# A change to a kernel

A Trainium2 kernel in raw Bass. Each change is traced through the code before it is run; then its result is given, and at the end why.

## The inputs

From the reference program:

~~~python
D_MODEL = 1024
BATCH = 1
SEQ = 512
DEPTH = 2
N_MIXERS = 2
HEAD_DIM = 128
N_MAIN_HEADS = 12
N_MEM_HEADS = 4
N_MEM = 256
INNER = (N_MAIN_HEADS + N_MEM_HEADS) * HEAD_DIM
MAIN_W = N_MAIN_HEADS * HEAD_DIM
MEM_W = N_MEM_HEADS * HEAD_DIM
RET_KEY_DIM = HEAD_DIM // 2
BLOCK_Q = 128
RET_CHUNK = 128
ROPE_BASE = 10000.0
EPS = 1e-6
NEG = -1e30
FOX_IN = 3 * MAIN_W + N_MAIN_HEADS + MEM_W + INNER
RET_IN = 2 * N_MAIN_HEADS * RET_KEY_DIM + MAIN_W + MEM_W + INNER
N_FOX = len(range(0, DEPTH, N_MIXERS))
N_RET = len(range(1, DEPTH, N_MIXERS))
DEPTH_2 = 1
DILATED_PATTERNS = ((128, 1), (512, 4), (2048, 16))
N_GROUPS = len(DILATED_PATTERNS)
HEADS_PER_GROUP = 4
N_HEADS_A = N_GROUPS * HEADS_PER_GROUP
QKV_WIDTH = N_HEADS_A * HEAD_DIM
ATTN_OUT = HEADS_PER_GROUP * HEAD_DIM
CONV_DIM = D_MODEL
CONV_WIDTH = 31
D_FF = 2816
FFN_CONV_WIDTH = 3
N_BUCKETS = 32
MAX_DISTANCE = 2048
IN_WIDTH = 3 * QKV_WIDTH + 2 * CONV_DIM + 2 * D_MODEL
RMS_EPS = 1e-6
LN_EPS = 1e-5
def setup_inputs(seed=0):
    out = dict(first_inputs(seed))
    for name, value in second_inputs(seed + 1).items():
        if name != "x":
            out[name + "_2"] = value
    return out
def setup_inputs(seed=0):
    import zlib
    import numpy as np
    out = dict(_drawn_inputs(seed))
    spreads = {}
    factors = {'mem_norm_g': 8.0, 'b_gate_2': 8.0, 'conv_ln_b_2': 3.381, 'ffn_conv_b_2': 3.38}
    for name, (base, spread) in spreads.items():
        noise = np.random.default_rng([zlib.crc32(name.encode()), seed]).standard_normal(out[name].shape)
        drawn = base * np.exp(spread * noise) if base else spread * noise
        out[name] = __import__('jax').numpy.asarray(drawn.astype(out[name].dtype))
    for name, factor in factors.items():
        out[name] = (out[name] * factor).astype(out[name].dtype)
    return out
~~~

## The kernel

This version passes the check below. Parts that the changes do not touch are left out, as marked.

~~~python
from contextlib import ExitStack
from typing import NamedTuple
import concourse.bass as bass
import numpy as np
from concourse import mybir
F32 = mybir.dt.float32
F32R = mybir.dt.float32r
BF16 = mybir.dt.bfloat16
ALU = mybir.AluOpType
ACT = mybir.ActivationFunctionType
AX = mybir.AxisListType.X
P = 128
S = 512
D = 1024
KC = D // P
NT = S // P
# ... lines 17 to 25 left out
DK = P // 2
EPS = 1e-6
LN_EPS = 1e-5
NEG = -1e30
SCALE = float(P) ** -0.5
GROUPS = 3
JOINED = 4
CONV = 31
FFC = 3
D_FF = 2816
# ... lines 36 to 42 stand in the diff
RING = 4
HI_AHEAD, LO_AHEAD = 3, 2
class Phase(NamedTuple):
    B: int
    G: int
    nb: int
    ng: int
    def n(self, i, b):
        return i * self.nb + (self.B + b)
    def place(self, par, b):
        return par * self.nb + self.B + b
    def slot(self, par, b):
        return self.place(par, b) % RING
# ... lines 56 to 59 left out
def phases():
    out, B, G = {}, 0, 0
    for name, turns, nb, ng in (
        ("forget", 1, 1, 1), ("fox", HEADS, 4, 4), ("mem0", MEM_HEADS, 4, 4), ("wo0", KC // 2, 4, 2),
        ("ret", HEADS // 2, 6, 6), ("mem1", MEM_HEADS, 4, 4), ("wo1", KC // 2, 4, 2),
        ("glu", KC, 2, 2), ("dil", 1, 9 * JOINED, 9 * JOINED), ("mix", KC, 4, 4),
        ("out", KC // 2, 2, 2), ("up", FC, 2, 2), ("down", KC // 2, 6, 2)):
        out[name] = Phase(B, G, nb, ng)
        B += turns * nb
        G += turns * ng
    return out, B
V_NORM, V_FINAL, V_MEM, V_BGATE, V_DWB, V_LNG, V_LNB = 0, 16, 24, 32, 48, 56, 64
V_MPRE, V_MPOST, V_FPRE, V_FPOST, V_ROWS = 72, 80, 88, 96, 104
V_FINALPRE, V_HALFGATE, V_COLS = 104, 112, 128
def build(nc, t, out):
    PH, TOTAL = phases()
    order = list(PH)
    ctx = ExitStack()
    with ctx:
        def sb(name, shape, dt=F32, scope=ctx):
            return scope.enter_context(nc.sbuf_tensor(name, shape, dt))
        def pb(name):
            return ctx.enter_context(nc.psum_tensor(name, [P, 512], F32))
        def sem(name):
            return ctx.enter_context(nc.semaphore(name))
# ... lines 85 to 87 left out
        whi = [sb(f"whi{s}", [P, KC, P], F32R) for s in range(RING)]
        with ExitStack() as landing:
            wraw = [sb(f"wraw{s}", [P, KC, P], F32, landing) for s in range(RING)]
        wlo = [sb(f"wlo{s}", [P, KC, P], F32R) for s in range(RING)]
# ... lines 92 to 94 left out
        vec = sb("vec", [P, V_COLS])
        dwT = sb("dwT", [P, KC * CONV + 8])
# ... lines 97 to 106 left out
        with ExitStack() as begin:
# ... lines 108 to 110 left out
            dwrows = sb("dwrows", [CONV, D], F32, begin)
            ffrows = sb("ffrows", [2 * FC, 4, P], F32, begin)
# ... lines 113 to 141 left out
        with ExitStack() as two:
            C = sb("C", [P, KC, S], F32, two)
            Ah = sb("Ah", [P, JOINED, S], F32R, two)
            Al = sb("Al", [P, JOINED, S], F32R, two)
# ... lines 146 to 148 left out
            with ExitStack() as conv:
                cin = sb("cin", [P, KC, S + CONV - 1], F32, conv)
            with ExitStack() as norm:
                squares = sb("squares", [P, KC, S], F32, norm)
            Cl = sb("Cl", [P, KC, S], F32R, two)
            Ch = sb("Ch", [P, KC, S], F32R, two)
            with ExitStack() as dil:
                dq = [[sb(f"dq{a}{g}", [P, S], F32, dil) for g in range(GROUPS)] for a in range(2)]
                dk = [[sb(f"dk{a}{g}", [P, S], F32, dil) for g in range(GROUPS)] for a in range(2)]
                dv = [[sb(f"dv{a}{g}", [P, NT, P], F32, dil) for g in range(GROUPS)] for a in range(2)]
                dvT = sb("dvT", [P, S], F32, dil)
# ... lines 160 to 167 stand in the diff
                Gl = sb("Gl", [P, KC, S], F32R, mix)
                ya = sb("ya", [P, S], F32, mix)
                mixed = sb("mixed", [P, S], F32, mix)
        with ExitStack() as three:
            Y = sb("Y", [P, KC, S], F32, three)
            with ExitStack() as ending:
                otile = sb("otile", [P, NT, D], F32, ending)
            Fh = sb("Fh", [P, FC, S], F32R, three)
# ... lines 176 to 191 stand in the diff
            return bass.AP(b_dram.tensor, (g * JOINED + j) * GROUPS * REACH + g * REACH,
                           [[1, P], [1, 256 if g == 0 else S]])
        w_landed = [sem(f"w_landed{s}") for s in range(RING)]
        w_hi = sem("w_hi")
        w_lo = sem("w_lo")
        w_used = sem("w_used")
        evac = sem("evac")
        in_x, in_mem, in_vec, in_const = sem("in_x"), sem("in_mem"), sem("in_vec"), sem("in_const")
        in_rope, in_bucket, in_c, in_btab = sem("in_rope"), sem("in_bucket"), sem("in_c"), sem("in_btab")
        in_decay = [sem(f"in_decay{e}") for e in range(2)]
        act_turn, sp_turn = sem("act_turn"), sem("sp_turn")
        c_stored, b_stored = sem("c_stored"), sem("b_stored")
        dve_own, act_own = sem("dve_own"), sem("act_own")
        consts, rb_set = sem("consts"), sem("rb_set")
        turned0 = sem("turned0")
        taken0 = sem("taken0")
        mem_sq, mem_rms, mem_scaled, mem_turned, mem_hi, mem_lo = (sem(x) for x in ("mem_sq", "mem_rms", "mem_scaled", "mem_turned", "mem_hi", "mem_lo"))
        b_made, b_out, o_last = sem("b_made"), sem("b_out"), sem("o_last")
        h_hi, h_ready = sem("h_hi"), sem("h_ready")
        sq_ready, sq2_ready, acc_done = sem("sq_ready"), sem("sq2_ready"), sem("acc_done")
        stats, rms_ready, sq2_scaled = sem("stats"), sem("rms_ready"), sem("sq2_scaled")
        f_step, f_act, c_ready = sem("f_step"), sem("f_act"), sem("c_ready")
        scores, maxed, exped, normed = sem("scores"), sem("maxed"), sem("exped"), sem("normed")
        turned, probs_out, pv_done, o_done = sem("turned"), sem("probs_out"), sem("pv_done"), sem("o_done")
        v_turned, v_out, z_tanh, gated = sem("v_turned"), sem("v_out"), sem("z_tanh"), sem("gated")
        r_scores, r_decayed, r_pv, r_ob, r_ms, r_rms, r_out = (sem(x) for x in ("r_scores", "r_decayed", "r_pv", "r_ob", "r_ms", "r_rms", "r_out"))
        r_vturned, r_v, r_swap, r_roped, r_tanh, r_table = (sem(x) for x in ("r_vturned", "r_v", "r_swap", "r_roped", "r_tanh", "r_table"))
        g_tanh, g_in, g_conv = sem("g_tanh"), sem("g_in"), sem("g_conv")
        l_mean, l_centred, l_sq, l_var, l_rms, l_normed, l_tanh, l_gated, l_hi, l_lo = (sem(x) for x in (
            "l_mean", "l_centred", "l_sq", "l_var", "l_rms", "l_normed", "l_tanh", "l_gated", "l_hi", "l_lo"))
# ... lines 222 to 228 stand in the diff
        o_turned, o_act, o_dve, stored = sem("o_turned"), sem("o_act"), sem("o_dve"), sem("stored")
        def since(eng, s, value):
            if not isinstance(value, int) or value > 0:
                eng.wait_ge(s, value)
        def apart(eng, counter):
            eng.sem_inc(counter, 1)
        class Own:
            def __init__(self, eng, s):
                self.eng, self.s, self.base, self.k = eng, s, 0, 0
            def mark(self, ins):
                ins.then_inc(self.s, 1)
                self.k += 1
            def settle(self):
                self.eng.wait_ge(self.s, self.base + self.k)
            def turns(self, first, last, per, i):
                self.start = self.base + self.k
                self.base, self.k, self.per = self.start + (i - first) * per, 0, per
                self.end = self.start + (last - first) * per
# ... lines 247 to 257 left out
        QKV = GROUPS * JOINED * P
        GLU0, GATES0 = 3 * QKV, 3 * QKV + 2 * D
        def source(name, i, b):
# ... lines 261 to 264 left out
            if name in ("mem0", "mem1"):
# ... lines 266 to 269 left out
            if name in ("wo0", "wo1"):
# ... lines 271 to 274 left out
            if name == "glu":
                return w_win, i * P + (GLU0 + b * D), 0, 8
            if name == "dil":
                j, (g, c) = b // 9, divmod(b % 9, 3)
                return w_win, c * QKV + (g * JOINED + j) * P, 0, 8
            if name == "mix":
# ... lines 281 to 291 left out
        def rows_of(name, i, b, ahead):
            n = PH[name].n(i, b) + ahead
            if isinstance(n, int):
                of = next(x for x in reversed(order) if PH[x].B <= n)
                return source(of, *divmod(n - PH[of].B, PH[of].nb))[3]
            return 4 if name == "mix" and b + ahead == 3 else 8
# ... lines 298 to 301 left out
        def _(sp):
            def load(name, i, b, par=0):
# ... lines 304 to 308 left out
                sp.dma_start(wraw[s][:, 0:rows, :], w[:, row:row + rows, bass.ds(col, P)]).then_inc(w_landed[s], 16)
# ... lines 310 to 340 left out
        def _(pool):
            def split(name, i, b, par=0):
                ph = PH[name]
                n, s = ph.n(i, b) + LO_AHEAD, (ph.place(par, b) + LO_AHEAD) % RING
                if isinstance(n, int) and n >= TOTAL:
                    return
                r = rows_of(name, i, b, LO_AHEAD)
                pool.wait_ge(w_hi, n + 1)
                pool.tensor_tensor(wlo[s][:, 0:r, :], wraw[s][:, 0:r, :], whi[s][:, 0:r, :].bitcast(F32), ALU.subtract).then_inc(w_lo, 1)
# ... lines 350 to 359 left out
            for n in range(LO_AHEAD):
                pool.wait_ge(w_hi, n + 1)
                pool.tensor_tensor(wlo[n][:], wraw[n][:], whi[n][:].bitcast(F32), ALU.subtract).then_inc(w_lo, 1)
# ... lines 363 to 382 left out
            def ret_turn(i, par):
                for b in range(6):
                    split("ret", i, b, par)
                    if b in (3, 5):
                        e = b // 5
                        since(pool, r_decayed, 2 * i + (e - 1))
                        src = t["c_decay"][2 * i + e] if isinstance(i, int) else t["c_decay"][bass.ds(2 * i + e, 1)].rearrange("a p n -> (a p) n")
                        pool.dma_start(decay[e][:], src).then_inc(in_decay[e], 16)
            def biases(j):
                at = 0
                for g in range(GROUPS):
                    w = 256 if g == 0 else S
# ... lines 395 to 402 stand in the diff
                        for b in range(PH[name].nb):
                            split(name, h * pars + par, b, par)
            fox_turn(0)
            with pool.Fori(1, HEADS) as i:
                fox_turn(i)
            turns("mem0")
            turns("wo0")
            ret_turn(0, 0)
            ret_turn(1, 1)
# ... lines 412 to 428 stand in the diff
        @block.scalar
        def _(act):
            own = Own(act, act_own)
            f = act.activation
            def split(name, i, b, par=0):
                ph = PH[name]
                n, n0 = ph.n(i, b) + HI_AHEAD, ph.place(par, b) + HI_AHEAD
                if isinstance(n, int) and n >= TOTAL:
                    return
                s = n0 % RING
                act.wait_ge(w_landed[s], landed(ph, i, n0, par))
                r = rows_of(name, i, b, HI_AHEAD)
                since(act, w_used, n - (RING - 1))
                f(whi[s][:, 0:r, :], wraw[s][:, 0:r, :], ACT.Copy).then_inc(w_hi, 1)
            def landed(ph, i, n0, par):
                return (i - par) * (16 * ph.nb // RING) + 16 * (n0 // RING + 1)
            def rms_of(src, dst, k, ready=stats):
                act.wait_ge(ready, k)
                own.mark(f(src[:], src[:], ACT.Ln, bias=EPS))
                own.settle()
                f(dst[:], src[:], ACT.Exp, scale=-0.5).then_inc(rms_ready, 1)
            for x, row, rows in (("norm_g", V_NORM, 16), ("final_norm_g", V_FINAL, 8), ("mem_norm_g", V_MEM, 8),
                                 ("b_gate_2", V_BGATE, 16), ("conv_dw_b_2", V_DWB, 8), ("conv_ln_g_2", V_LNG, 8),
# ... lines 452 to 459 left out
            for n in range(HI_AHEAD):
                act.wait_ge(w_landed[n], 16)
                f(whi[n][:], wraw[n][:], ACT.Copy).then_inc(w_hi, 1)
# ... lines 463 to 466 left out
            for c in range(KC):
                act.wait_ge(x_done, c + 1)
                f(Hh[:, c, :], X[:, c, :], ACT.Identity, scale=vec[:, V_NORM + c:V_NORM + c + 1]).then_inc(h_hi, 1)
                since(act, start_sq_used, c - 1)
                f((sq, squared)[c % 2][:], X[:, c, :], ACT.Square).then_inc(start_sq, 1)
# ... lines 472 to 474 left out
            for a in range(MT):
                if a:
                    act.wait_ge(mem_sq, a)
                f(memsq[:], memin[:, a, :], ACT.Square, accum_out=small[:, 20 + a:21 + a]).then_inc(mem_sq, 1)
# ... lines 479 to 481 left out
            f(small[:, 24:26], small[:, 22:24], ACT.Exp, scale=-0.5).then_inc(mem_rms, 1)
            for c in range(KC):
                act.wait_ge(mem_turned, c + 1)
                f(Mh[:, c, :], A[c % 4][:, 0:NMEM], ACT.Identity, scale=vec[:, V_MEM + c:V_MEM + c + 1]).then_inc(mem_hi, 1)
# ... lines 486 to 490 left out
            f(c_hi, f_b, ACT.Copy, scale=-1.0).then_inc(c_ready, 1)
# ... lines 492 to 505 left out
            def z_and_v(name, i, u):
                act.wait_ge(evac, PH[name].g(i, 3) + 1)
                f(ztanh[:], z[0][:], ACT.Tanh, scale=0.5).then_inc(z_tanh, 1)
# ... lines 509 to 534 left out
            def ret_square(r):
# ... lines 536 to 538 left out
                f(osq, PV[:], ACT.Square).then_inc(r_ob, 1)
            def ret_rms(r, bank):
# ... lines 541 to 544 left out
                f(orms, bank[:], ACT.Exp, scale=-0.5).then_inc(r_rms, 1)
            def ret_swap(i, b):
                ph = PH["ret"]
                act.wait_ge(w_used, ph.n(i, b) + 1)
                src = proj[ph.bank(b)]
# ... lines 550 to 555 left out
            def ret_turn(i, before, par):
# ... lines 557 to 576 left out
                for e in range(2):
                    since(act, r_table, i * 2 + e)
                    f(ztanh[:], z[e][:], ACT.Tanh, scale=0.5).then_inc(r_tanh, 1)
            def wo_step(name, i, kk):
# ... lines 581 to 592 left out
                f(hc, xc, ACT.Identity, scale=col(V_NORM + 8 if L == 0 else V_FINALPRE)).then_inc(h_hi, 1)
                since(act, acc_done, c + KC * L)
                apart(act, act_turn)
                f(sq[:], xc, ACT.Square).then_inc(sq_ready, 1)
                if L == 1:
                    f(sq2[:], xc, ACT.Square, scale=col(V_FINAL)).then_inc(sq2_ready, 1)
# ... lines 599 to 637 left out
            f(rms1[:], VT[:], ACT.Exp, scale=-0.5).then_inc(rms_ready, 1)
            rms_of(VT, rms, 3)
            def glu_turn(i, par):
                split("glu", i, 0, par)
                split("glu", i, 1, par)
                act.wait_ge(evac, PH["glu"].g(i, 1) + 1)
                f(ctanh, cgate, ACT.Tanh, scale=0.5).then_inc(g_tanh, 1)
# ... lines 645 to 647 left out
            def d_exp(h, i):
                w = 2 * P * (i + 1) + (P if i == 0 else 2 * P)
                act.wait_ge(d_maxed, NT * h + i + 1)
# ... lines 651 to 659 left out
            def d_result(h):
                act.wait_ge(d_pv, NT * (h + 1))
                f(Ah[:, h, :], PV[:], ACT.Copy).then_inc(d_hi, 1)
# ... lines 663 to 665 left out
            def layer_norm(b):
# ... lines 667 to 671 left out
                if b == 3:
# ... lines 673 to 675 left out
                    f(acc[:], A[3][:], ACT.Exp, scale=-0.5).then_inc(l_rms, 1)
                if 4 <= b < 8:
                    for c in (2 * b - 8, 2 * b - 7):
# ... lines 679 to 682 left out
                        f(squares[:, c, :], C[:, c, :], ACT.Tanh, scale=0.5).then_inc(l_tanh, 1)
                if 5 <= b < 9:
                    for c in (2 * b - 10, 2 * b - 9):
                        act.wait_ge(l_gated, c + 1)
                        f(Ch[:, c, :], C[:, c, :], ACT.Copy, scale=0.5).then_inc(l_hi, 1)
# ... lines 688 to 703 left out
            def mix_tanh(i, b):
                act.wait_ge(evac, PH["mix"].g(i, b) + 1)
                base = V_HALFGATE + 8 * b
                col = vec[:, base + i:base + i + 1] if isinstance(i, int) else vec[:, bass.ds(i + base, 1)]
                apart(act, act_turn)
                f((ta, tc)[b][:], mg[:], ACT.Tanh, scale=0.5, bias=col).then_inc(m_tanh, 1)
            def mix_hi(i):
                act.wait_ge(m_mixed, i + 1)
                apart(act, act_turn)
                f(Gh[:, i, :] if isinstance(i, int) else Gh[:, bass.ds(i, 1), :].rearrange("p a n -> p (a n)"),
                  mixed[:], ACT.Copy, scale=0.5).then_inc(m_hi, 1)
            last = JOINED - 1
            d_vtok(last, 2)
            for b in range(3):
                d_exp(last, b)
                split("mix", 0, b)
# ... lines 720 to 725 left out
            split("mix", 0, 3)
            with act.Fori(1, KC) as i:
                split("mix", i, 0)
                mix_hi(i - 1)
                mix_tanh(i, 0)
                split("mix", i, 1)
                mix_tanh(i, 1)
                split("mix", i, 2)
                split("mix", i, 3)
            mix_hi(KC - 1)
            def post_square(name, c, k, gi):
# ... lines 737 to 740 left out
                f(sq[:], yc_, ACT.Square).then_inc(sq_ready, 1)
# ... lines 742 to 745 left out
                        split("out", i, b, par)
                        post_square("out", i * 2 + b, i * 2 + (2 * KC + b), PH["out"].g(i, b))
            rms_of(VT, rms, 4)
            for c in range(KC):
                act.wait_ge(x_done, KC + c + 1)
                f(Hh[:, c, :], X[:, c, :], ACT.Identity, scale=vec[:, V_FPRE + c:V_FPRE + c + 1]).then_inc(h_hi, 1)
                since(act, x_sq_used, c - 1)
                f((sq, sq2)[c % 2][:], X[:, c, :], ACT.Square).then_inc(x_sq, 1)
            rms_of(VT, rms, KC, x_sq_used)
            def taps_of(i, tap, b):
# ... lines 756 to 778 stand in the diff
                for par in range(2):
                    up_turn(h * 2 + par, True, par)
            up_turn(FC - 2, True, 0)
            up_turn(FC - 1, True, 1)
            up_last(FC - 1)
            def down_turn(i):
                for b in range(6):
                    split("down", i, b, i % 2)
                    if b % 3 == 2:
                        kk = b // 3
                        post_square("down", i * 2 + kk, i * 2 + (3 * KC + kk), PH["down"].g(i, kk))
# ... lines 790 to 792 left out
            for x in (0, 1, 2, 3, 6, 7):
                h, i = divmod(x, NT)
                act.wait_ge(o_turned, x + 1)
                f(otile[:, i, h * S:(h + 1) * S], piece[x][:], ACT.Copy).then_inc(o_act, 1)
        @block.vector
        def _(dve):
            own = Own(dve, dve_own)
            tt, ts, stt = dve.tensor_tensor, dve.tensor_scalar, dve.scalar_tensor_tensor
            def ch(x, c):
# ... lines 802 to 813 stand in the diff
            dve.tensor_copy(ones2[:], acc[0:2, 0:P])
            dve.wait_ge(turned0, 1)
            own.mark(dve.tensor_copy(vec[:, 0:V_ROWS], PV[:, 0:V_ROWS]))
            own.settle()
            tt(vec[:, V_FINALPRE:V_FINALPRE + 8], vec[:, V_FINAL:V_FINAL + 8], vec[:, V_MPRE:V_MPRE + 8], ALU.mult)
            ts(vec[:, V_HALFGATE:V_HALFGATE + 16], vec[:, V_BGATE:V_BGATE + 16], 0.5, None, ALU.mult).then_inc(taken0, 1)
            for step in range(KC + 1):
                if step < KC:
                    c = step
                    dve.wait_ge(turned0, 2 + c)
                    dve.tensor_copy(X[:, c, :], A[c % 4][:]).then_inc(x_done, 1)
                if step:
                    c = step - 1
                    dve.wait_ge(h_hi, c + 1)
                    stt(Hl[:, c, :], X[:, c, :], vec[:, V_NORM + c:V_NORM + c + 1], Hh[:, c, :].bitcast(F32),
                        ALU.mult, ALU.subtract).then_inc(h_ready, 1)
# ... lines 830 to 833 left out
            for a in range(MT):
                ts(memin[:, a, :], memin[:, a, :], small[:, 24 + a:25 + a], None, ALU.mult).then_inc(mem_scaled, 1)
            for c in range(KC):
                dve.wait_ge(mem_hi, c + 1)
                stt(Ml[:, c, :], A[c % 4][:, 0:NMEM], vec[:, V_MEM + c:V_MEM + c + 1], Mh[:, c, :].bitcast(F32),
                    ALU.mult, ALU.subtract).then_inc(mem_lo, 1)
            for x in range(4):
                dve.wait_ge(b_made, x + 1)
                dve.tensor_copy(bias_rows[:, x * 480:(x + 1) * 480], A[x][0:HEADS, 0:480]).then_inc(b_out, 1)
            dve.wait_ge(evac, 1)
            dve.wait_ge(in_vec, 16 * 12)
            own.mark(ts(f_x, f_x, forget_b, None, ALU.add))
            own.settle()
            own.mark(ts(f_a, f_x, -1.0, None, ALU.mult))
            dve.memset(f_one, 1.0).then_inc(f_step, 1)
            own.settle()
            tt(f_a, f_a, f_x, ALU.min).then_inc(f_step, 1)
            own.mark(ts(f_x, f_x, 0.0, None, ALU.min))
            own.settle()
            dve.wait_ge(f_act, 2)
            tt(f_a, f_x, f_a, ALU.subtract).then_inc(f_step, 1)
            dve.wait_ge(f_step, 3)
            dve.tensor_tensor_scan(f_b, f_one, f_a, 0.0, ALU.mult, ALU.add).then_inc(f_step, 1)
            dve.wait_ge(c_ready, 1)
            dve.wait_ge(b_stored, 16)
            stt(c_lo, f_b, -1.0, c_hi.bitcast(F32), ALU.mult, ALU.subtract).then_inc(c_ready, 1)
            dve.wait_ge(turned0, 2 + KC)
            ts(dwT[:, 0:KC * CONV], PV[:, 0:KC * CONV], 0.5, None, ALU.mult)
            dve.tensor_copy(ffT[:], PV[:, 256:256 + 8 * FC]).then_inc(taken0, 1)
            def softmax(u, widths, at):
# ... lines 864 to 868 left out
                ts(negmax, tops, -1.0, None, ALU.mult).then_inc(maxed, 1)
# ... lines 870 to 878 left out
            def gate_of(u):
                dve.wait_ge(z_tanh, u + 1)
                stt(gate[0][:], ztanh[:], 1.0, z[0][:], ALU.add, ALU.mult).then_inc(gated, 1)
            def head_out(u, head, last=False):
                dve.wait_ge(pv_done, u + 1)
                dve.wait_ge(gated, u + 1)
                stt(ob[:], PV[:], 0.5, gate[0][:], ALU.mult, ALU.mult).then_inc(o_done, 1)
# ... lines 886 to 893 left out
            def softmax_turn(name, i, u, before, head):
# ... lines 895 to 900 left out
                stt(q[:] if name == "fox" else qm, proj[ph.bank(0)][:], SCALE, rms[:], ALU.mult, ALU.mult).then_inc(evac, 1)
# ... lines 902 to 933 left out
            def ret_out(r, e):
# ... lines 935 to 941 left out
                tt(ch(Ol, r), ob[:], ch(Oh, r).bitcast(F32), ALU.subtract).then_inc(r_out, 1)
            def rope(i, b, dst):
# ... lines 944 to 946 left out
                tt(dst[:], proj[ph.bank(b)][:], rcos[:], ALU.mult).then_inc(evac, 1)
# ... lines 948 to 950 left out
                tt(dst[:], dst[:], swapped, ALU.add).then_inc(r_roped, 1)
            def ret_turn(i, before):
# ... lines 953 to 972 left out
                for e in range(2):
                    dve.wait_ge(r_tanh, i * 2 + (e + 1))
                    stt(gate[e][:], ztanh[:], 1.0, z[e][:], ALU.add, ALU.mult).then_inc(r_table, 1)
            def wo_step(name, i, kk):
# ... lines 977 to 984 left out
                tt(ch(X, c), ch(X, c), proj[ph.bank(kk)][:], ALU.add).then_inc(evac, 1)
                dve.wait_ge(h_hi, c + (KC * (L + 1) + 1))
                stt(ch(Hl, c), ch(X, c), col(V_NORM + 8 if L == 0 else V_FINALPRE), ch(Hh, c).bitcast(F32),
                    ALU.mult, ALU.subtract).then_inc(h_ready, 1)
# ... lines 989 to 998 left out
                else:
                    dve.wait_ge(acc_done, c + KC * L)
                    tt(acc[:], acc[:], sq[:], ALU.add).then_inc(acc_done, 1)
# ... lines 1002 to 1011 left out
            with dve.Fori(2, HEADS) as i:
                own.turns(2, HEADS, 4, i)
# ... lines 1014 to 1016 left out
            with dve.Fori(1, MEM_HEADS) as i:
                own.turns(1, MEM_HEADS, 4, i)
# ... lines 1019 to 1025 left out
            own.mark(tt(rcos[:], rcos[:], rms[:], ALU.mult))
            own.mark(tt(rsin[:], rsin[:], rms[:], ALU.mult))
            own.settle()
            ret_turn(0, False)
            ret_turn(1, True)
            with dve.Fori(1, HEADS // 4) as h:
                own.turns(1, HEADS // 4, 16, h)
# ... lines 1033 to 1036 left out
            softmax_turn("mem1", 0, u, "ret", 0)
            with dve.Fori(1, MEM_HEADS) as i:
                own.turns(1, MEM_HEADS, 4, i)
                softmax_turn("mem1", i, i + u, "mem", i + (HEADS - 1))
            own.after()
            wo_turn("wo1", 0, HEADS + 2 * MEM_HEADS)
            with dve.Fori(1, KC // 2) as i:
                own.turns(1, KC // 2, 2, i)
                wo_turn("wo1", i, 0)
            own.after()
            dve.wait_ge(rms_ready, 3)
            own.mark(tt(acc2[:], acc2[:], rms1[:], ALU.mult))
            own.settle()
            tt(acc2[:], acc2[:], rms1[:], ALU.mult).then_inc(sq2_scaled, 1)
            dve.wait_ge(rms_ready, 4)
            own.mark(tt(rms[:], rms[:], rms1[:], ALU.mult))
            own.settle()
# ... lines 1054 to 1068 stand in the diff
                            ins.then_inc(g_conv, 1)
                        yield
            conv = convolution()
# ... lines 1072 to 1090 stand in the diff
                dve.wait_ge(g_in, c + 1)
            def d_soft(h, i):
                a = h % 2
                w0, w = (P if i == 0 else 2 * P), P * (i + 1)
                dve.wait_ge(d_scores, NT * h + i + 1)
                dve.wait_ge(in_btab, 16 * GROUPS * (h + 1))
                since(dve, d_turned, NT * h + i)
                for g, (at, wide, off) in enumerate(((0, w0, 0), (w0, w, 256), (w0 + w, w, 256 + S))):
                    ins = dve.tensor_tensor_reduce(dS[:, at:at + wide], A[g][:, 0:wide], btab[:, off:off + wide], 1.0, -3e38,
                                                   ALU.add, ALU.max, tops[:, g:g + 1])
                own.mark(ins)
                own.settle()
                own.mark(dve.reduce_max(rinv[:, 1:2], tops[:, 0:GROUPS], AX))
                own.settle()
                ts(negmax[:, 0:1], rinv[:, 1:2], -1.0, None, ALU.mult).then_inc(d_maxed, 1)
            def d_norm(h, i):
                w0, w = (P if i == 0 else 2 * P), P * (i + 1)
                dve.wait_ge(d_exped, NT * h + i + 1)
                own.mark(dve.reciprocal(rinv[:, 0:1], rowsum[:, 0:1]))
                own.settle()
                ts(dS[:, 0:w0 + 2 * w], dS[:, 0:w0 + 2 * w], rinv[:, 0:1], None, ALU.mult).then_inc(d_normed, 1)
            def d_result(h):
                dve.wait_ge(d_hi, h + 1)
                tt(Al[:, h, :], PV[:], Ah[:, h, :].bitcast(F32), ALU.subtract).then_inc(d_lo, 1)
            def layer_norm(b):
                if b == 1:
                    dve.wait_ge(l_mean, 1)
                    for c in range(KC):
                        tt(C[:, c, :], C[:, c, :], A[3][:], ALU.subtract).then_inc(l_centred, 1)
                if 4 <= b < 8:
                    dve.wait_ge(l_rms, 1)
                    for c in (2 * b - 8, 2 * b - 7):
                        tt(C[:, c, :], C[:, c, :], acc[:], ALU.mult).then_inc(l_normed, 1)
                if 5 <= b < 9:
                    for c in (2 * b - 10, 2 * b - 9):
                        dve.wait_ge(l_tanh, c + 1)
                        stt(C[:, c, :], squares[:, c, :], 1.0, C[:, c, :], ALU.add, ALU.mult).then_inc(l_gated, 1)
                if 6 <= b:
                    for c in (2 * b - 12, 2 * b - 11):
                        dve.wait_ge(l_hi, c + 1)
                        stt(Cl[:, c, :], C[:, c, :], 0.5, Ch[:, c, :].bitcast(F32), ALU.mult, ALU.subtract).then_inc(l_lo, 1)
            ph = PH["dil"]
            for h in range(JOINED):
                for b in range(9):
                    g, c = divmod(b, 3)
                    nb = 9 * h + b
                    arrived("dil", 0, nb)
                    src = proj[ph.bank(nb)][:]
                    if c == 0:
                        stt(dq[h % 2][g][:], src, SCALE, rms[:], ALU.mult, ALU.mult).then_inc(evac, 1)
                    elif c == 1:
                        tt(dk[h % 2][g][:, ::-1], src, rms[:], ALU.mult).then_inc(evac, 1)
# ... lines 1143 to 1154 stand in the diff
                        layer_norm(b)
# ... lines 1156 to 1162 stand in the diff
                arrived("mix", i, b)
                tt(mg[:], proj[PH["mix"].bank(b)][:], rms[:], ALU.mult).then_inc(evac, 1)
            def mix_norm(i):
                col = vec[:, V_FINAL + i:V_FINAL + i + 1] if isinstance(i, int) else vec[:, bass.ds(i + V_FINAL, 1)]
                own.mark(stt(ch(X, i), ch(X, i), col, rms1[:], ALU.mult, ALU.mult))
            def mix_conv(i):
                arrived("mix", i, 2)
                dve.wait_ge(m_tanh, i * 2 + 2)
                stt(yc[:], tc[:], 1.0, proj[PH["mix"].bank(2)][:], ALU.add, ALU.mult).then_inc(evac, 1)
            def mix_sum(i):
                arrived("mix", i, 3)
                stt(ya[:], ta[:], 1.0, proj[PH["mix"].bank(3)][:], ALU.add, ALU.mult).then_inc(evac, 1)
                dve.wait_ge(evac, PH["mix"].g(i, 3) + 1)
                tt(mixed[:], ya[:], yc[:], ALU.add).then_inc(m_mixed, 1)
            def mix_lo(i):
                dve.wait_ge(m_hi, i + 1)
                stt(ch(Gl, i), mixed[:], 0.5, ch(Gh, i).bitcast(F32), ALU.mult, ALU.subtract).then_inc(m_lo, 1)
            last = JOINED - 1
# ... lines 1181 to 1196 left out
            with dve.Fori(1, KC) as i:
                own.turns(1, KC, 1, i)
# ... lines 1199 to 1207 left out
            def add_square(k):
                dve.wait_ge(sq_ready, k)
                dve.wait_ge(acc_done, k - 1)
                tt(acc[:], acc[:], sq[:], ALU.add).then_inc(acc_done, 1)
            dve.wait_ge(stats, 3)
            own.mark(dve.memset(acc[:], 0.0))
            own.settle()
            with dve.Fori(0, KC // 2) as i:
                for b in range(2):
                    arrived("out", i, b)
                    dve.tensor_copy(ch(Y, i * 2 + b), proj[PH["out"].bank(b)][:]).then_inc(evac, 1)
                    add_square(i * 2 + (2 * KC + b + 1))
            dve.wait_ge(rms_ready, 5)
            for step in range(KC + 2):
                if step < KC:
                    c = step
                    stt(Y[:, c, :], Y[:, c, :], vec[:, V_MPOST + c:V_MPOST + c + 1], rms[:], ALU.mult, ALU.mult).then_inc(y_scaled, 1)
                if 0 <= step - 1 < KC:
                    c = step - 1
                    dve.wait_ge(y_scaled, c + 1)
                    tt(X[:, c, :], X[:, c, :], Y[:, c, :], ALU.add).then_inc(x_done, 1)
                if 0 <= step - 2:
                    c = step - 2
                    dve.wait_ge(x_done, KC + c + 1)
                    dve.wait_ge(h_hi, 3 * KC + c + 1)
                    stt(Hl[:, c, :], X[:, c, :], vec[:, V_FPRE + c:V_FPRE + c + 1], Hh[:, c, :].bitcast(F32),
                        ALU.mult, ALU.subtract).then_inc(h_ready, 1)
            dve.memset(ug[:, 0:FFC - 1], 0.0)
            own.mark(dve.memset(uv[:, 0:FFC - 1], 0.0))
            own.settle()
            dve.wait_ge(rms_ready, 6)
# ... lines 1239 to 1267 stand in the diff
                    ins = stt(dst[:], src[:, 0:S], taps_of(i, 0, b), dst[:], ALU.mult, ALU.add)
                    if b == 0:
# ... lines 1270 to 1287 stand in the diff
            def down_turn(i):
                for b in range(6):
                    if b % 3 == 2:
                        kk = b // 3
                        arrived("down", i, b)
                        dve.tensor_copy(ch(Y, i * 2 + kk), proj[PH["down"].bank(kk)][:]).then_inc(evac, 1)
                        add_square(i * 2 + (3 * KC + kk + 1))
            for i in range(KC // 2):
                down_turn(i)
            dve.wait_ge(rms_ready, 7)
            for step in range(KC + 1):
                if step < KC:
                    c = step
                    stt(Y[:, c, :], Y[:, c, :], vec[:, V_FPOST + c:V_FPOST + c + 1], rms[:], ALU.mult, ALU.mult).then_inc(y_scaled, 1)
                if step:
                    c = step - 1
                    dve.wait_ge(y_scaled, KC + c + 1)
                    tt(X[:, c, :], X[:, c, :], Y[:, c, :], ALU.add).then_inc(x_done, 1)
# ... lines 1306 to 1309 left out
        def _(pe):
            mm = pe.matmul
            def products(name, i, b, kk, acts, n=S, first=True, last=True, chunks=KC, each=None, par=0):
                ph = PH[name]
                s = ph.slot(par, b)
                if first:
                    since(pe, evac, ph.g(i, kk) - 1)
                pe.wait_ge(w_lo, ph.n(i, b) + 1)
                dst = proj[ph.bank(kk)][:, 0:n]
                ah, al, base = acts
                for c in range(chunks):
# ... lines 1321 to 1323 left out
                    mm(dst, whi[s][:, c, :], xh, start=(first and c == 0), stop=False)
                    mm(dst, whi[s][:, c, :], xl, start=False, stop=False)
                    ins = mm(dst, wlo[s][:, c, :], xh, start=False, stop=(last and c == chunks - 1))
# ... lines 1327 to 1331 left out
            pe.transpose(PV[:, 0:V_ROWS], vrows[:], ident[0:V_ROWS, 0:V_ROWS]).then_inc(turned0, 1)
            pe.wait_ge(in_x, 16 * NT)
            for c in range(KC):
                if c > 3:
                    pe.wait_ge(x_done, c - 3)
                for i in range(NT):
                    ins = pe.transpose(A[c % 4][:, i * P:(i + 1) * P], xin[:, i, c * P:(c + 1) * P], ident[:])
# ... lines 1339 to 1357 left out
            for x in range(4):
                pe.wait_ge(mem_lo, 5 + x)
                mm(A[x][0:HEADS, 0:480], rb[:], hot[:, x * 480:(x + 1) * 480], start=True, stop=True).then_inc(b_made, 1)
# ... lines 1361 to 1369 left out
            def fox_scores(u):
# ... lines 1371 to 1373 left out
                for i in range(NT):
# ... lines 1375 to 1377 left out
                    mm(A[i][:, w - P:w], identb[:], maskb[:], start=False, stop=True).then_inc(scores, 1)
            def mem_scores(name, i, u):
                pe.wait_ge(evac, PH[name].g(i, 1) + 1)
                pe.wait_ge(probs_out, u)
                for j in range(NT):
                    mm(A[j][:, 0:NMEM], qm[:, j * P:(j + 1) * P], km, start=True, stop=True).then_inc(scores, 1)
# ... lines 1384 to 1540 left out
            products("glu", 0, 0, 0, H, each=lambda c: pe.wait_ge(h_ready, 2 * KC + c + 1))
# ... lines 1542 to 1580 left out
            def d_values(h, g):
                pe.wait_ge(evac, PH["dil"].g(0, 9 * h + 3 * g + 2) + 1)
# ... lines 1583 to 1586 left out
            for h in range(JOINED):
                for b in range(9):
# ... lines 1589 to 1596 left out
                    if h == JOINED - 1 and b == 0:
                        pe.wait_ge(g_conv, KC)
# ... lines 1599 to 1624 left out
            pe.wait_ge(d_lo, JOINED)
# ... lines 1626 to 1655 left out
            def down_turn(i):
                for b in range(6):
                    kk, x = divmod(b, 3)
                    if b < 3:
                        pe.wait_ge(u_lo, min(8 * (x + 1), FC))
# ... lines 1661 to 1712 left out
~~~

## The check

Each version is built for the chip and then run in the instruction-level simulator with its race detector on. The run must end, and the outputs must be finite and agree with the reference within bounds. A version can fail by a data race, a semaphore race, a deadlock, NaN or inf, wrong values, a read of memory that it has not written, or a refusal by the build. The simulator fills memory that was never written with NaN and refuses most reads of bytes that still belong to an earlier tile.

## Change 1, to the kernel above

~~~diff
--- before.py
+++ after.py
@@ -36,7 +36,7 @@
 FC = D_FF // P
 REACH = 640
 BUCKETS = 32
-TAPS_GLU, TAPS_DIL = 12, 6
+TAPS_GLU, TAPS_DIL = (6, 5), ((4, 3), (3, 3), (3, 3))
 TRI = [0, 512, 896, 1152]
 GELU_C = 0.7978845608028654
 GELU_A = 0.044715
@@ -160,8 +160,6 @@
                 dS = sb("dS", [P, 1280], F32, dil)
                 dST = sb("dST", [P, 1280], F32, dil)
                 btab = sb("btab", [P, 256 + 2 * S], F32, dil)
-            cval = dq[0][0][:, :]
-            cgate = dq[0][1][:, :]
             ctanh = dq[0][2][:, :]
             with ExitStack() as mix:
                 Gh = sb("Gh", [P, KC, S], F32R, mix)
@@ -176,16 +174,14 @@
             Fl = sb("Fl", [P, FC, S], F32R, three)
             ug = sb("ug", [P, S + 16], F32, three)
             uv = sb("uv", [P, S + 16], F32, three)
-            cg = sb("cg", [P, S], F32, three)
-            cv = sb("cv", [P, S], F32, three)
-            gs = sb("gs", [P, S], F32, three)
-            gw = sb("gw", [P, S], F32, three)
-            ff = sb("ff", [P, S], F32, three)
+            gelu = sb("gelu", [P, S], F32, three)
         proj = [pb(f"proj{i}") for i in range(2)]
         A = [pb(f"A{i}") for i in range(4)]
         PV = pb("PV")
         VT = pb("VT")
         piece = [*A, *proj, PV, VT]
+        cval, cgate, conv_sum = A[0][:], A[1][:], A[3][:]
+        ff = PV
         c_dram = nc.dram_tensor("c_scratch", (2, HEADS, S), F32R, kind="Internal").ap()
         b_dram = nc.dram_tensor("bias_scratch", (HEADS, GROUPS * REACH), F32, kind="Internal").ap()
         def bias_ap(g, j):
@@ -222,7 +218,7 @@
         d_scores, d_maxed, d_exped, d_normed, d_turned, d_out, d_pv = (sem(x) for x in ("d_scores", "d_maxed", "d_exped", "d_normed", "d_turned", "d_out", "d_pv"))
         d_vturned, d_v, d_hi, d_lo = sem("d_vturned"), sem("d_v"), sem("d_hi"), sem("d_lo")
         m_tanh, m_mixed, m_hi, m_lo = sem("m_tanh"), sem("m_mixed"), sem("m_hi"), sem("m_lo")
-        u_conv0, u_sq, u_arg, u_tanh, u_f, u_hi, u_lo = (sem(x) for x in ("u_conv0", "u_sq", "u_arg", "u_tanh", "u_f", "u_hi", "u_lo"))
+        u_conv0, u_tanh, u_f, u_hi, u_lo = (sem(x) for x in ("u_conv0", "u_tanh", "u_f", "u_hi", "u_lo"))
         u_gate = sem("u_gate")
         start_sq, start_sq_used = sem("start_sq"), sem("start_sq_used")
         x_done, y_scaled, x_sq, x_sq_used = sem("x_done"), sem("y_scaled"), sem("x_sq"), sem("x_sq_used")
@@ -395,8 +391,6 @@
                     pool.dma_start(btab[:, at:at + w], bias_ap(g, j)).then_inc(in_btab, 16)
                     at += w
             def turns(name):
-                if name == "mix":
-                    pool.wait_ge(w_lo, PH[name].B + LO_AHEAD)
                 pars = pairs(name)
                 with pool.Fori(0, TURNS[name] // pars) as h:
                     for par in range(pars):
@@ -412,17 +406,19 @@
             with pool.Fori(1, HEADS // 4) as h:
                 for par in range(2):
                     ret_turn(h * 2 + par, par)
-            for name in ("mem1", "wo1"):
+            for name in ("mem1", "wo1", "glu"):
                 turns(name)
             pool.wait_ge(b_stored, 16)
             pool.wait_ge(rms_ready, 4)
             biases(0)
-            for h in range(1, JOINED):
-                pool.wait_ge(d_maxed, NT * h)
-                biases(h)
-            for name in ("mix", "out"):
+            for h in range(JOINED):
+                for b in range(9):
+                    split("dil", 0, 9 * h + b)
+                if h:
+                    pool.wait_ge(d_maxed, NT * h)
+                    biases(h)
+            for name in ("mix", "out", "up"):
                 turns(name)
-            pool.wait_ge(w_lo, PH["down"].B + LO_AHEAD)
             for i in range(TURNS["down"]):
                 for b in range(6):
                     split("down", i, b, i % 2)
@@ -756,23 +752,21 @@
                 at = tap * 2 * FC + b * FC
                 return ffT[:, i + at:i + at + 1] if isinstance(i, int) else ffT[:, bass.ds(i + at, 1)]
             def up_last(i):
-                act.wait_ge(u_arg, i + 1)
-                f(gs[:], gw[:], ACT.Tanh, scale=GELU_C).then_inc(u_tanh, 1)
                 act.wait_ge(u_f, i + 1)
                 apart(act, act_turn)
                 f(Fh[:, i, :] if isinstance(i, int) else Fh[:, bass.ds(i, 1), :].rearrange("p a n -> p (a n)"),
                   ff[:], ACT.Copy).then_inc(u_hi, 1)
             def up_turn(i, before, par):
                 ph = PH["up"]
-                for b, (src, dst) in enumerate(((ug, cg), (uv, cv))):
+                for b, (src, dst) in enumerate(((ug, A[par]), (uv, A[2 + par]))):
                     split("up", i, b, par)
-                    if before and b == 0:
-                        up_last(i - 1)
                     act.wait_ge(evac, ph.g(i, b) + 1)
                     apart(act, act_turn)
                     f(dst[:], src[:, FFC - 1:FFC - 1 + S], ACT.Identity, scale=taps_of(i, 2, b), bias=taps_of(i, 3, b)).then_inc(u_conv0, 1)
+                    if before and b == 0:
+                        up_last(i - 1)
                 act.wait_ge(u_gate, i + 1)
-                f(gs[:], cg[:], ACT.Square).then_inc(u_sq, 1)
+                f(gelu[:], A[par][:], ACT.Gelu_apprx_tanh).then_inc(u_tanh, 1)
             up_turn(0, False, 0)
             up_turn(1, True, 1)
             with act.Fori(1, FC // 2 - 1) as h:
@@ -802,12 +796,6 @@
                 return x[:, c, :] if isinstance(c, int) else x[:, bass.ds(c, 1), :].rearrange("p a n -> p (a n)")
             def arrived(name, i, b):
                 dve.wait_ge(w_used, PH[name].n(i, b) + 1)
-            def split(name, i, b, par=0):
-                ph = PH[name]
-                n, s = ph.n(i, b) + LO_AHEAD, (ph.place(par, b) + LO_AHEAD) % RING
-                r = rows_of(name, i, b, LO_AHEAD)
-                dve.wait_ge(w_hi, n + 1)
-                tt(wlo[s][:, 0:r, :], wraw[s][:, 0:r, :], whi[s][:, 0:r, :].bitcast(F32), ALU.subtract).then_inc(w_lo, 1)
             dve.memset(mean_d[:], 1.0 / D)
             own.mark(dve.memset(acc[:], 1.0))
             own.settle()
@@ -1054,15 +1042,16 @@
             own.mark(dve.memset(cin[:, :, 0:CONV - 1], 0.0))
             def convolution():
                 for c in range(KC):
+                    since(dve, g_conv, c)
                     dve.wait_ge(g_in, c + 1)
                     own.settle()
-                    own.mark(ts(C[:, c, :], cin[:, c, 0:S], dwT[:, c * CONV:c * CONV + 1], vec[:, V_DWB + c:V_DWB + c + 1],
+                    own.mark(ts(conv_sum, cin[:, c, 0:S], dwT[:, c * CONV:c * CONV + 1], vec[:, V_DWB + c:V_DWB + c + 1],
                                 ALU.mult, ALU.add))
                     yield
                     for tap in range(1, CONV):
                         own.settle()
-                        ins = stt(C[:, c, :], cin[:, c, tap:tap + S], dwT[:, c * CONV + tap:c * CONV + tap + 1], C[:, c, :],
-                                  ALU.mult, ALU.add)
+                        ins = stt(conv_sum if tap < CONV - 1 else C[:, c, :], cin[:, c, tap:tap + S],
+                                  dwT[:, c * CONV + tap:c * CONV + tap + 1], conv_sum, ALU.mult, ALU.add)
                         if tap < CONV - 1:
                             own.mark(ins)
                         else:
@@ -1072,19 +1061,16 @@
             def taps(n):
                 for _ in range(n):
                     next(conv, None)
-            dve.wait_ge(w_lo, PH["glu"].B + LO_AHEAD)
             for c in range(KC):
                 ph = PH["glu"]
                 arrived("glu", c, 0)
                 tt(cval, proj[ph.bank(0)][:], rms[:], ALU.mult).then_inc(evac, 1)
-                split("glu", c, 0, c % 2)
                 if c:
-                    taps(TAPS_GLU // 2)
+                    taps(TAPS_GLU[0])
                 arrived("glu", c, 1)
                 tt(cgate, proj[ph.bank(1)][:], rms[:], ALU.mult).then_inc(evac, 1)
-                split("glu", c, 1, c % 2)
                 if c:
-                    taps(TAPS_GLU // 2)
+                    taps(TAPS_GLU[1])
                 dve.wait_ge(g_tanh, c + 1)
                 own.settle()
                 stt(cin[:, c, CONV - 1:], ctanh, 1.0, cval, ALU.add, ALU.mult).then_inc(g_in, 1)
@@ -1143,12 +1129,11 @@
                     else:
                         since(dve, d_vturned, GROUPS * h + g)
                         tt(dvT[:, ::-1], src, rms[:], ALU.mult).then_inc(evac, 1)
-                    split("dil", 0, nb)
                     busy = h and b % 2 == 0 and b < 8
                     if busy:
                         d_soft(h - 1, b // 2)
                     if h < JOINED - 1:
-                        taps(TAPS_DIL // 2)
+                        taps(TAPS_DIL[h][0])
                     elif b == 0:
                         taps(KC * CONV)
                     else:
@@ -1156,7 +1141,7 @@
                     if busy:
                         d_norm(h - 1, b // 2)
                     if h < JOINED - 1:
-                        taps(TAPS_DIL // 2)
+                        taps(TAPS_DIL[h][1])
                     if h and b == 8:
                         d_result(h - 1)
             def mix_gate(i, b):
@@ -1239,29 +1224,23 @@
             def taps_of(i, tap, b):
                 at = tap * 2 * FC + b * FC
                 return ffT[:, i + at:i + at + 1] if isinstance(i, int) else ffT[:, bass.ds(i + at, 1)]
-            def up_last(i, part):
-                if part == 0:
-                    dve.wait_ge(u_sq, i + 1)
-                    own.mark(ts(gw[:], gs[:], GELU_A, 1.0, ALU.mult, ALU.add))
-                    own.settle()
-                    tt(gw[:], gw[:], cg[:], ALU.mult).then_inc(u_arg, 1)
-                    dve.wait_ge(u_tanh, i + 1)
-                    own.mark(stt(cg[:], gs[:], 1.0, cg[:], ALU.add, ALU.mult))
-                    own.settle()
-                    stt(ff[:], cg[:], 0.5, cv[:], ALU.mult, ALU.mult).then_inc(u_f, 1)
-                else:
-                    dve.wait_ge(u_hi, i + 1)
-                    tt(ch(Fl, i), ff[:], ch(Fh, i).bitcast(F32), ALU.subtract).then_inc(u_lo, 1)
+            def up_f(i, par):
+                dve.wait_ge(u_tanh, i + 1)
+                stt(ff[:], gelu[:], 1.0, A[2 + par][:], ALU.mult, ALU.mult).then_inc(u_f, 1)
+            def up_lo(i):
+                dve.wait_ge(u_hi, i + 1)
+                tt(ch(Fl, i), ff[:], ch(Fh, i).bitcast(F32), ALU.subtract).then_inc(u_lo, 1)
             def up_turn(i, before, par):
                 ph = PH["up"]
                 own.settle()
-                for b, (src, dst) in enumerate(((ug, cg), (uv, cv))):
+                for b, src in enumerate((ug, uv)):
                     arrived("up", i, b)
                     tt(src[:, FFC - 1:FFC - 1 + S], proj[ph.bank(b)][:], rms[:], ALU.mult).then_inc(evac, 1)
-                    split("up", i, b, par)
-                    if before:
-                        up_last(i - 1, b)
-                for b, (src, dst) in enumerate(((ug, cg), (uv, cv))):
+                    if before and b == 0:
+                        up_f(i - 1, 1 - par)
+                    elif before:
+                        up_lo(i - 1)
+                for b, (src, dst) in enumerate(((ug, A[par]), (uv, A[2 + par]))):
                     dve.wait_ge(u_conv0, i * 2 + (b + 1))
                     own.mark(stt(dst[:], src[:, 1:1 + S], taps_of(i, 1, b), dst[:], ALU.mult, ALU.add))
                     own.settle()
@@ -1270,18 +1249,17 @@
                         ins.then_inc(u_gate, 1)
                     else:
                         own.mark(ins)
-            dve.wait_ge(w_lo, PH["up"].B + LO_AHEAD)
             up_turn(0, False, 0)
             up_turn(1, True, 1)
             with dve.Fori(1, FC // 2 - 1) as h:
-                own.turns(1, FC // 2 - 1, 10, h)
+                own.turns(1, FC // 2 - 1, 6, h)
                 for par in range(2):
                     up_turn(h * 2 + par, True, par)
             own.after()
             up_turn(FC - 2, True, 0)
             up_turn(FC - 1, True, 1)
-            up_last(FC - 1, 0)
-            up_last(FC - 1, 1)
+            up_f(FC - 1, 1)
+            up_lo(FC - 1)
             dve.wait_ge(stats, 4)
             own.mark(dve.memset(acc[:], 0.0))
             own.settle()
~~~

### Trace

1. The hunks, in order.
- Constants: `TAPS_GLU = (6, 5)`, `TAPS_DIL` becomes three pairs.
- `cval`, `cgate` leave `dq[0][0]`, `dq[0][1]`; `ctanh` stays in SBUF.
- `cg, cv, gs, gw, ff` go and `gelu` comes; `cval, cgate, conv_sum` are banks `A[0], A[1], A[3]`; `ff = PV`.
- Semaphores `u_sq`, `u_arg` go.
- Pool: handover waits on `w_lo` go; Pool now splits glu, dil and up too, with `biases(h)` after the nine splits of head h.
- ACT up: `Gelu_apprx_tanh` replaces Square plus Tanh; `up_last` moves after the first Identity; destinations are `A[par]`, `A[2 + par]`.
- DVE: `split` goes; the convolution accumulates in `conv_sum`; tap counts change.
- DVE up: `up_last` becomes `up_f` and `up_lo`; `own.turns` counts 6 instead of 10.

2. Splits on Pool. Is any block skipped, doubled or out of order? `turns("glu")` covers n = B+2 up to two blocks into dil. The dil loop covers `9*h+b` = 0..35, ending two blocks into mix; mix, out and up follow, then down. All `w_lo` increments are now on one engine in block order, so the removed handover waits have no second incrementer to guard against. For symbolic n, `rows_of` gives 8, or 4 for the mix case. The trip out of up reaches down blocks 0 and 1; the printed lines do not show their row count, but ACT and the old DVE code asked the same function with a symbolic n. The slot is free because ACT waits `w_used, n - (RING - 1)` before `w_hi`. `TURNS` and `pairs` are left out. Nothing fails in the printed part.

3. Can Pool deadlock in dil? After splits 9..17, blocks through 19 have `w_lo`. Pool then waits `d_maxed >= 4`, which DVE reaches at h=1, b=6, block 15. Head 1's softmax needs `in_btab >= 96`, supplied by `biases(1)` right after. At h=2, blocks reach 28 and the wait needs block 24; at h=3, blocks reach 37 and the wait needs block 33. `btab` is rewritten only after `d_maxed` shows its readers finished. No cycle.

4. Tap counts. One channel yields 31 times, so eight need 248. Glu gives 7*11 = 77, dil gives 9*(7+6+6) = 171, in total 248. The flush at h=3, b=0 finds the generator's work done, and `g_conv` reaches 8. Channel 0 starts at glu c=1 with `g_in` 1; channel 1 starts at the 32nd step, at c=3, when `g_in` is 3. Closed.

5. PSUM operands of the convolution. `tt(cval, proj..., rms)` has one PSUM input, and each `stt` has SBUF `cin` and PSUM `conv_sum`. The Trainium skill's PSUM page says a VectorE instruction may take at most one tensor input from PSUM; that holds, and all outputs are fp32. `since(dve, g_conv, c)` orders the reuse of `conv_sum` across channels, and `own.settle()` orders the taps. The layer norm mean also uses `A[3]`, but the PE waits `g_conv, KC` first. ACT reads `A[1]` while DVE may write `A[3]`: different banks. `d_soft` reads `A[0..2]`. Whether the omitted PE lines put transposes of dS in `A[3]` cannot be read; no verdict rests on that.

6. `cval` and `cgate` reuse. ACT reads `cgate` after `evac`, and DVE passes `g_tanh, c + 1` before the next trip. `cval` is read by the `cin` instruction, followed by `dve.wait_ge(g_in, c + 1)`. Dil scores into `A[0]` come after dil evacuations, later in DVE order. Closed.

7. Up, values and legality. Old: 0.5*(tanh+1)*cg*cv, the tanh form of gelu times cv. New: gelu of `A[par]` times `A[2 + par]`. In `up_f` only `A[2 + par]` is a PSUM input; in `up_lo` only `ff`. The ScalarE page names a `gelu_apprx_tanh` set and says Copy and Identity are in every set. `gelu` is written before `u_tanh`, and `up_f` waits on that. Closed.

8. Up, a middle trip, i=2, par=0. DVE starts with `own.settle()`, evacuates b=0, then `up_f(1, 1)` waits `u_tanh >= 2` and reads `A[3]`. Its last writer is turn 1's b=1 `stt`, given `own.mark(ins)` and covered by that `own.settle()`. ACT writes `A[0]`, waits `u_f >= 2`, copies PV and increments `u_hi`; DVE's `up_lo(1)` waits it after evacuating b=1. ACT's Gelu rewrites `gelu` only after `u_f`. No cycle and no overlap. Marks per turn are three (one for b=0, two for b=1), and two turns make 6, which matches `own.turns`.

9. Up, the last trip, i=21, par=1. Does the same settling protect `up_f(FC - 1, 1)`? The DVE stream is:
- b=0: `stt` on `A[1]` marked, settled, then the final `stt` with `u_gate` reaching 22;
- b=1: wait `u_conv0 >= 44`, `stt` on `A[3]` marked, `own.settle()`, final `stt` on `A[3]` with `own.mark(ins)`;
- `up_f(21, 1)`: `dve.wait_ge(u_tanh, 22)`, then `stt(ff[:], gelu[:], 1.0, A[3][:], ...)`.
No next `up_turn` begins, so no `own.settle()` follows the last mark.

10. Could `u_tanh >= 22` cover the b=1 write? ACT's Gelu waits only `u_gate >= 22`, which comes from b=0, before either b=1 `stt`. So nothing waited on carries completion of the final write of `A[3]`. The removed `up_last(FC - 1, 0)` had `own.mark(ts(gw...))` and `own.settle()` before it read `cv`; that settle also covered the b=1 mark, and it left with the block. The hunk is contiguous here: `up_turn(FC - 1, True, 1)`, `up_f(FC - 1, 1)`, with no hidden line between.

11. Does queue order on VectorE suffice? The VectorE page states that the pipeline DRAIN does not make a same-engine read-after-write safe and that a semaphore or one intervening DVE operation removes the measured stale read; here the reader directly follows the writer. The kernel settles every such pair elsewhere, for instance `reciprocal` before `ts` in `d_norm`. This is an unordered write and read of `A[3]`, on every schedule.

12. Remaining: `up_lo(21)` waits `u_hi`, which follows `u_f`, so PV is ordered. The down phase waits on `u_lo`.

13. Weighing. Pool rescheduling, tap totals, PSUM operand counts and the steady up loop hold as far as printed. The fault is the tail: `up_f(FC - 1, 1)` reads `A[3]` after the final b=1 `stt` without waiting for its own mark. It lies in straight-line code and does not depend on timing for the missing order. The forecast is that the race detector reports a data race there; the values might still come out right in the simulator.

Verdict before the run: it fails with a data race (chance of passing: 9 in 100).

### Result

The version failed with a data race.

~~~text
RaceCondition: Single-core race (core 0)
READ(A3) without proper synchronization with prior op WRITE(A3) which is DVE instruction #1414, but this READ is only synchronized with DVE instructions through #1413.
Prior Instruction I-5579 : DVE TensorScalarPtr wait:S[dve_own]>=507 out=[dt.float32@A3_set:[[512, 128], [1, 512]]] in=[dt.float32@uv_set:[[528, 128], [1, 512]], dt.float32@ffT_set+43:[[176, 128], [1, 1]], dt.float32@A3_set:[[512, 128], [1, 512]]] op0=AluOpType.mult reverse0=False op1=AluOpType.add reverse1=False apply_transpose=False is_tensor_scalar_addr=False is_scalar_tensor_tensor=True is_tensor_tensor_scan=False negate_second_output=False  update:S[dve_own]++1
Current Instruction I-5581 : DVE TensorScalarPtr wait:S[u_tanh]>=22 out=[dt.float32@PV_set:[[512, 128], [1, 512]]] in=[dt.float32@gelu_set:[[512, 128], [1, 512]], 1, dt.float32@A3_set:[[512, 128], [1, 512]]] op0=AluOpType.mult reverse0=False op1=AluOpType.mult reverse1=False apply_transpose=False is_tensor_scalar_addr=False is_scalar_tensor_tensor=True is_tensor_tensor_scan=False negate_second_output=False  update:S[u_f]++1
~~~

## Trying a fix

Steps 9 and 10 found it: DVE instruction #1414 (I-5579) is the last marked `stt` on `A[3]`, and I-5581, `up_f(21, 1)`, waits only `u_tanh` >= 22. It needs that `dve_own` mark; settling before the tail call leaves steady turns alone.

~~~diff
--- before.py
+++ after.py
@@ -1259,4 +1259,5 @@
             up_turn(FC - 2, True, 0)
             up_turn(FC - 1, True, 1)
+            own.settle()
             up_f(FC - 1, 1)
             up_lo(FC - 1)
~~~

The new wait counts every mark through I-5579, which raises `dve_own` itself, so the read of `A[3]` is ordered and the wait must end. It adds no mark, so later counts stand, and other turns already settle on entry. The remaining risk is what the run had not reached: the down phase, the last transposes into the reused banks, and the values with `Gelu_apprx_tanh`. The printed waits on `u_lo` cover the first two. Chance of passing: 88 in 100.

The patched version passed the check.

The run confirms that `own.settle()` closes the reported race and that no later fault stopped this version; it was not run on a chip. The patch cures the fault: it waits for the write that `up_f` reads, and keeps the whole change. The forecast's "The printed waits on `u_lo` cover the first two" is partly a guess, since the PE lines of the last transposes are left out.

## Why change 1 failed

The deciding rule is the one behind the message: a VectorE read of what VectorE wrote needs a wait that covers the write's completion, or an explicit drain. In the original kernel `up_last(FC - 1, 0)` marked `gw` and settled before reading `cv`. The VectorE page measures stale reads of a `[P,1]` scalar operand and of the tail of a tile just written; whether this whole-tile read of `A[3]` would go wrong on a chip is unclear (not run).

The trace in hindsight. The forecast was right, and steps 9 and 10 decided it. Recounts hold: 7*11 + 171 = 248 taps, `in_btab` 96, `u_conv0` 44, six marks per two turns.

Step 11 is false in "The kernel settles every such pair elsewhere": in `mix_sum`, `ya` into `mixed` is ordered by `dve.wait_ge(evac, PH["mix"].g(i, 3) + 1)`, not by `own.settle()`, and pairs in left-out lines cannot be read.

Step 2 is false in "ACT and the old DVE code asked the same function with a symbolic n": both reach down blocks 0 and 1 from turns called with integers, `up_turn(FC - 2, True, 0)` or `up_turn(FC - 1, True, 1)`, so `rows_of` asked `source` for the row count. Pool's `turns("up")` passes a loop value and gets 8. The lines of `source` for down are left out; the pass shows no fault there.

Steps 2 and 5 rest partly on left-out lines (`TURNS`, the dil PE code). The patched version's pass shows that the simulator found no fault there. No second fault showed.

To carry over. When a removed block contained a counter wait and the loop relies on the next trip's opening wait, check the final trip's tail: each same-engine read of what the last marked write wrote must follow a completion wait that covers that write, or an explicit drain.
